# A change to a kernel

A Trainium2 kernel in Tile for eight cores. Each change is traced through the code before it is run; then its result is given, and at the end why.

## The inputs

From the reference program:

~~~python
D_MODEL = 2048
BATCH = 1
SEQ = 128
DEPTH = 1
DEC_BATCH = 1
DEC_SEQ = 512
PAST_LEN = 128
GRID_W = 64
N_MOD = 6
EPS = 1e-6
DN_HEADS = 8
DN_DK = 128
DN_DV = 128
DN_CHUNK = 64
CONV_K = 3
QK_W = DN_HEADS * DN_DK
V_W = DN_HEADS * DN_DV
GM_GROUPS = 8
GM_CH = 128
GM_WIDTH = GM_GROUPS * GM_CH
GM_CHUNK = 128
N_IN = 2 * QK_W + 2 * V_W + 4 * DN_HEADS + 2 * GM_WIDTH + 2 * D_MODEL
PEER_HEADS = 8
PEER_NKEYS = 128
PEER_EXPERTS = PEER_NKEYS * PEER_NKEYS
PEER_DKEY = 256
PEER_TOPK = 16
PEER_TOKEN_BLOCK = 128
kernel_name = "hybrid_deltanet_gmlp_peer_diffusion_step"
_drawn_inputs = setup_float32
def setup_float32(seed: int = 0) -> dict:
    key = jax.random.key(0)
    ks = jax.random.split(key, 32)
    f32 = jnp.float32
    L, D = DEPTH, D_MODEL
    nrm = lambda k, shape, scale: jax.random.normal(k, shape, f32) * scale
    dt = jnp.exp(jax.random.uniform(ks[11], (L, 2, DN_HEADS), f32, np.log(1e-3), np.log(1e-1)))
    return {
        'x_prompt': nrm(ks[0], (BATCH, SEQ, D), 1.0),
        'x_sample': nrm(ks[1], (DEC_BATCH, DEC_SEQ, D), 1.0),
        'state_delta': nrm(ks[2], (DEC_BATCH, DEPTH, 2, DN_HEADS, DN_DK, DN_DV), DN_DK ** -0.5),
        'c': nrm(ks[3], (DEC_BATCH, D), 1.0),
        'c_ctx': nrm(ks[4], (D,), 1.0),
        'w_mod': nrm(ks[5], (L, D, N_MOD * D), D ** -0.5),
        'b_mod': nrm(ks[6], (L, N_MOD * D), 0.02),
        'norm_mix': 1.0 + nrm(ks[7], (L, D), 0.02),
        'w_in': nrm(ks[8], (L, D, N_IN), D ** -0.5),
        'conv_w': nrm(ks[9], (L, CONV_K, 2 * QK_W + V_W), CONV_K ** -0.5),
        'dn_a_log': jnp.log(jax.random.uniform(ks[10], (L, 2, DN_HEADS), f32, 1.0, 16.0)),
        'dn_dt_bias': dt + jnp.log(-jnp.expm1(-dt)),
        'dn_norm': 1.0 + nrm(ks[12], (L, DN_DV), 0.02),
        'gm_norm': 1.0 + nrm(ks[13], (L, GM_WIDTH), 0.02),
        'gm_w_s': nrm(ks[14], (L, GM_GROUPS, GM_CHUNK, GM_CHUNK), GM_CHUNK ** -0.5),
        'gm_b_s': 1.0 + nrm(ks[15], (L, GM_GROUPS, GM_CHUNK), 0.02),
        'w_branch_a': nrm(ks[16], (L, V_W, D), V_W ** -0.5),
        'w_branch_b': nrm(ks[17], (L, GM_WIDTH, D), GM_WIDTH ** -0.5),
        'w_out': nrm(ks[18], (L, D, D), D ** -0.5),
        'norm_ffn': 1.0 + nrm(ks[19], (L, D), 0.02),
        'peer_w_query': nrm(ks[20], (L, D, PEER_HEADS, PEER_DKEY), D ** -0.5),
        'peer_sub_keys': nrm(ks[21], (L, PEER_HEADS, 2, PEER_NKEYS, PEER_DKEY // 2), (PEER_DKEY // 2) ** -0.5),
        'peer_u': nrm(ks[22], (L, PEER_EXPERTS, D), D ** -0.5),
        'peer_v': nrm(ks[23], (L, PEER_EXPERTS, D), PEER_HEADS ** -0.5),
        'norm_final': 1.0 + nrm(ks[24], (D,), 0.02),
    }
def setup_float32(seed=0):
    import zlib
    import numpy as np
    out = dict(_drawn_inputs(seed))
    spreads = {}
    factors = {'dn_norm': 22.505,
     'gm_norm': 20.016,
     'gm_b_s': 22.832,
     'norm_ffn': 10.89,
     'norm_final': 8.146}
    for name, (base, spread) in spreads.items():
        noise = np.random.default_rng([zlib.crc32(name.encode()), seed]).standard_normal(out[name].shape)
        drawn = base * np.exp(spread * noise) if base else spread * noise
        out[name] = __import__('jax').numpy.asarray(drawn.astype(out[name].dtype))
    for name, factor in factors.items():
        out[name] = (out[name] * factor).astype(out[name].dtype)
    return out
def setup_inputs():
    return {k: jnp.asarray(v).astype(jnp.bfloat16) for k, v in setup_float32(0).items()}
~~~

## The kernel

This version passes the check below. Parts that the changes do not touch are left out, as marked.

~~~python
import numpy as np
import ml_dtypes
import concourse.bass as bass
import concourse.tile as tile
from concourse import mybir
from concourse.kernels.custom_comms.mesh import tile_mesh_einops_device
DEBUG = False
F32 = mybir.dt.float32
BF = mybir.dt.bfloat16
U32 = mybir.dt.uint32
ACT = mybir.ActivationFunctionType
ALU = mybir.AluOpType
# ... lines 13 to 16 left out
def input_shard_spec():
    return {
        "x_prompt": (None, None, C8),
        "x_sample": (None, None, C8),
        "state_delta": (None, None, None, C8, None, None),
        "norm_mix": (None, C8),
        "norm_ffn": (None, C8),
        "norm_final": (C8,),
        "gm_norm": (None, C8),
        "gm_w_s": (None, C8, None, None),
        "gm_b_s": (None, C8, None),
        "dn_a_log": (None, None, C8),
        "dn_dt_bias": (None, None, C8),
        "w_branch_a": (None, None, C8),
        "w_branch_b": (None, None, C8),
        "w_out": (None, None, C8),
        "peer_w_query": (None, None, C8, None),
        "peer_sub_keys": (None, C8, None, None, None),
        "peer_u": (None, C8, None),
        "peer_v": (None, C8, None),
    }
def _pos_table():
    rows = 8
    r, col = np.meshgrid(np.arange(rows, dtype=np.float32), np.arange(64, dtype=np.float32), indexing="ij")
    freq = (1.0 / (np.float32(10000.0) ** (np.arange(512, dtype=np.float32) / np.float32(512)))).astype(np.float32)
    def enc(p):
        ang = p.reshape(-1, 1) * freq
        return np.concatenate([np.sin(ang), np.cos(ang)], axis=-1)
    return np.concatenate([enc(r), enc(col)], axis=-1).astype(np.float32)
def kernel(tc, ins, outs):
    nc = tc.nc
# ... lines 48 to 53 stand in the diff
            return
        d = nc.dram_tensor("dbg_" + name, list(shape), dt)
        if not isinstance(ap, (list, tuple)):
            nc.sync.dma_start(out=d[tuple(slice(None) for _ in shape)], in_=ap)
            return
        for h, (a, b) in enumerate(((0, 384), (384, 640))):
            nc.sync.dma_start(out=d[tuple(slice(None) for _ in shape[:-1]) + (slice(a, b),)], in_=ap[h])
    j = np.arange(128)
    ident = np.eye(128, dtype=np.float32)
    tu = (j[:, None] <= j[None, :]).astype(np.float32)
    tl = (j[:, None] >= j[None, :]).astype(np.float32)
    constf = np.concatenate([ident, tu, tl, np.ones((128, 128), np.float32)], axis=1)
    lv = []
    for lvl in range(7):
        b = 1 << lvl
        mf = ((j[None, :] // b) % 2 == 1) & (j[:, None] // b == j[None, :] // b - 1)
        lv.append(mf)
    masks = [m for m in lv] + [m.T for m in lv] + [tu, tl, -30000.0 * (1 - tu), -30000.0 * (1 - tl)]
    iota = np.broadcast_to(j[None, :].astype(np.float32), (128, 128))
# ... lines 73 to 76 left out
    cb_d = nc.inline_tensor(np.ascontiguousarray(constb), name="cb")
    pos_d = nc.inline_tensor(_pos_table(), name="posemb")
    hsel_d = nc.inline_tensor(np.ascontiguousarray(np.broadcast_to(np.eye(8, dtype=np.float32)[:, None, :], (8, 128, 8))), name="hsel")
    import contextlib
    es = contextlib.ExitStack()
    with es:
# ... lines 83 to 87 left out
        def iv():
            return ps.tile([128, 1024], F32, name="iv", tag="iv", bufs=2)
# ... lines 90 to 93 left out
        def sm(dt=F32):
            return ps.tile([128, 512 if dt == F32 else 1024], dt, name="sm", tag="sm", bufs=2)
# ... lines 96 to 99 left out
                tc, out, in_, repeat=repeat, rearrange=rearrange, sizes=sizes, replica_groups=GROUPS, stream=stream
            )
        d_ = nc.sync.dma_start
        cf = con.tile([128, 4, 128], F32, name="cf_s")
        cb = con.tile([128, 4, 128], BF, name="cb_s")
        hsel = con.tile([128, 8], F32, name="hsel_s")
        epsc = con.tile([128, 2], F32, name="epsc")
        mhalf = con.tile([128, 8], F32, name="mhalf")
        V.memset(mhalf[:], -0.5)
        V.memset(epsc[:, 0:1], EPS)
        identF, tuF, tlF, onesF = (cf[:, i, :] for i in range(4))
        identB, onesB, b128, iotaB = (cb[:, i, :] for i in range(4))
        p1s = contextlib.ExitStack()
        p1 = p1s.enter_context(tc.sbuf_pool(name="p1", bufs=1))
        p0s = contextlib.ExitStack()
        p0 = p0s.enter_context(tc.sbuf_pool(name="p0", bufs=1))
        def f640():
# ... lines 117 to 123 stand in the diff
        posb = p0.tile([128, 4, 256], F32, name="posb")
        xb = p0.tile([128, 5, 256], BF, name="xb")
        d_(out=posb[:], in_=pos_d[:, bass.ds(pid * 256, 256)].rearrange("(c p) d -> p c d", p=128))
        d_(out=xb[:, 1:5, :], in_=I["x_sample"][0].rearrange("(c p) d -> p c d", p=128))
        d_(out=xb[:, 0, :], in_=I["x_prompt"][0])
        crow = p0.tile([32, 128], BF, name="crow")
# ... lines 130 to 140 stand in the diff
            t = w8("wmod")
            d_(out=t[:], in_=wm[:, bass.ds(pid * 256 + i * 2048, 256)].rearrange("(k p) n -> p k n", p=128))
            return t
        wmods = {}
        wmods[1] = load_wmod(1)
        wmods[0] = load_wmod(0)
        wi = I["w_in"][0]
        def load_w(name, off, n, t=None):
            if t is None:
# ... lines 150 to 155 stand in the diff
        S.activation(junk[:], xb[:, 0, :], ACT.Square, accum_out=ss1[:, 0:1])
        for g in range(2):
            V.tensor_tensor(
                out=x0[:, 1 + 2 * g : 3 + 2 * g, :], in0=xb[:, 1 + 2 * g : 3 + 2 * g, :], in1=posb[:, 2 * g : 2 * g + 2, :], op=ALU.add
            )
            for c in (1 + 2 * g, 2 + 2 * g):
                S.activation(junk[:], x0[:, c, :], ACT.Square, accum_out=ss1[:, c : c + 1])
# ... lines 163 to 183 stand in the diff
            pst = fl()
            for m in range(2):
                for k in range(16):
                    T.matmul(
                        pst[:, m * 4 : m * 4 + 4],
                        lhsT=t[:, k, m * 128 : (m + 1) * 128],
                        rhs=cmat[:, k, :],
                        start=(k == 0),
                        stop=(k == 15),
# ... lines 193 to 199 stand in the diff
        x0T = [per.tile([128, 2, n], F32, name="x0T" + "AB"[h]) for h, n in enumerate((384, 256))]
        for m in range(2):
            pt = iv()
            for c in range(5):
                T.transpose(pt[:, c * 128 : (c + 1) * 128], x0[:, c, m * 128 : (m + 1) * 128], identF)
            for h, (a, b) in enumerate(HF):
                V.tensor_copy(x0T[h][:, m, :], pt[:, a:b])
        def rstd_cols(pool, ssg, n, nm, sqrt=False):
            sst = pool.tile([128, n], F32, name="sst" + nm)
            V.tensor_reduce(out=sst[:], in_=ssg[:].rearrange("p r c -> p c r"), axis=AX.X, op=ALU.add)
            S.activation(sst[:], sst[:], ACT.Sqrt, bias=epsc[:, 0:1], scale=1.0 / 2048)
            V.reciprocal(sst[:], sst[:])
            return sst
        def split(pool, col, n, nm):
            t = pool.tile([128, 2, n], BF, name="sp" + nm)
            V.tensor_copy(t[:, 0, :], col)
            V.tensor_tensor(out=t[:, 1, :], in0=col, in1=t[:, 0, :], op=ALU.subtract)
            return t
        def bcast_rows(dst, col, cs, rhs, extra=None):
            for n, c in enumerate(cs):
                o = dst[:, n * 128 : (n + 1) * 128]
                for q in range(2):
                    T.matmul(
                        o, lhsT=col[:, q, c : c + 1].broadcast_to([128, 128]), rhs=rhs,
                        start=(q == 0), stop=(q == 1 and extra is None),
                    )
                if extra is not None:
                    T.matmul(o, lhsT=identB, rhs=extra, start=False, stop=True)
        for i in (1, 0):
            do_mod(i)
# ... lines 230 to 236 stand in the diff
        hall = gab(per, lambda n: [128, 8, 2, n], "hall")
        def modulate(dst, x, rstd, cs, h, A, ish, pool, last=None):
            n = HF[h][1] - HF[h][0]
            rr = fl()
            bcast_rows(rr, rstd, cs, identB)
            for m in (1, 0):
                xn = last[m] if last is not None else pool.tile([128, 384], F32, name="xn", tag="xn", bufs=2)
                V.tensor_tensor(out=xn[:, 0:n], in0=x[h][:, m, :], in1=rr[:, 0:n], op=ALU.mult)
                for a, b, k in seg[h]:
                    if m == 0:
                        V.tensor_scalar(
                            out=dst[:, m, a:b], in0=xn[:, a:b], scalar1=A[:, m, k : k + 1], scalar2=modc[:, ish, m, k : k + 1],
                            op0=ALU.mult, op1=ALU.add,
                        )
                    else:
                        S.activation(
                            dst[:, m, a:b], xn[:, a:b], ACT.Identity, scale=A[:, m, k : k + 1], bias=modc[:, ish, m, k : k + 1]
                        )
# ... lines 255 to 298 stand in the diff
        wmods[2] = load_wmod(2)
        wmods[3] = load_wmod(3)
        def proj(W, c0, src, evac, nk=16):
            for h, (a, b) in enumerate(HF):
                pt = fl()
                n = b - a
                for k in range(nk):
                    rhs = src[h][:, k // 2, k % 2, :] if nk == 16 else src[h][:, k, :]
                    T.matmul(pt[:, 0:n], lhsT=W[:, k, c0 : c0 + 128], rhs=rhs, start=(k == 0), stop=(k == nk - 1))
                evac(pt[:, 0:n], h, a, b)
        def conv(W, s, dt):
            pre = f640()
            for a in (0, 129, 642):
                V.memset(pre[:, a : a + 1], 0.0)
            def ev(pt, h, a, b):
                if h == 0:
                    S.copy(pre[:, 1:129], pt[:, 0:128])
                    S.copy(pre[:, 130:386], pt[:, 128:384])
                else:
                    S.copy(pre[:, 386:642], pt)
            proj(W, 0, hall, ev)
            y = f640()[:, 0:641]
            V.tensor_scalar(out=y, in0=pre[:, 0:641], scalar1=cols[:, 14 + s : 15 + s], scalar2=None, op0=ALU.mult)
            V.scalar_tensor_tensor(
                out=y, in0=pre[:, 1:642], scalar=cols[:, 17 + s : 18 + s], in1=y, op0=ALU.mult, op1=ALU.add
            )
            V.scalar_tensor_tensor(
                out=y, in0=pre[:, 2:643], scalar=cols[:, 20 + s : 21 + s], in1=y, op0=ALU.mult, op1=ALU.add
# ... lines 327 to 330 left out
            V.scalar_tensor_tensor(out=o[:, 0:128], in0=th[:, 0:128], scalar=1.0, in1=y[:, 0:128], op0=ALU.add, op1=ALU.mult)
            V.scalar_tensor_tensor(
                out=o[:, 128:640], in0=th[:, 129:641], scalar=1.0, in1=y[:, 129:641], op0=ALU.add, op1=ALU.mult
            )
            return o[:, 0:640]
        cps2 = sm(BF)
        T.transpose(cps2[:, 0:15], rows[0:15, :], identB[0:15, 0:15])
        V.tensor_copy(cols[:, 14:29], cps2[:, 0:15])
        V.tensor_scalar(out=cols[:, 28:29], in0=cols[:, 28:29], scalar1=0.5, scalar2=None, op0=ALU.mult)
        kT = conv(wk, 1, BF)
        gp = sm()
        for c in range(5):
            h, o = (0, c) if c < 3 else (1, c - 3)
            for k in range(16):
                T.matmul(
                    gp[:, c * 32 : c * 32 + 32], lhsT=hall[h][:, k // 2, k % 2, o * 128 : (o + 1) * 128], rhs=wsm[:, k, :],
# ... lines 347 to 349 left out
        V.tensor_tensor(
            out=g32[:], in0=gp[:, 0:160].rearrange("p (a b) -> p a b", b=8),
            in1=hsel[:].unsqueeze(1).broadcast_to([128, 20, 8]), op=ALU.mult,
        )
        g4 = p1.tile([128, 5, 4], F32, name="g4")
        V.tensor_reduce(out=g4[:].rearrange("p c q -> p (c q)"), in_=g32[:], axis=AX.X, op=ALU.add)
        dtf = p1.tile([128, 2], F32, name="dtf")
        V.tensor_copy(dtf[:], dtb)
        ea = p1.tile([128, 2], F32, name="ea")
        S.activation(ea[:], alog, ACT.Exp)
# ... lines 360 to 362 left out
        V.tensor_scalar(out=beta[:], in0=beta[:], scalar1=0.5, scalar2=0.5, op0=ALU.mult, op1=ALU.add)
# ... lines 364 to 366 left out
        for d in range(2):
            V.tensor_scalar(out=za[:, d, :], in0=g4[:, :, 2 + d], scalar1=dtf[:, d : d + 1], scalar2=None, op0=ALU.add)
        V.scalar_tensor_tensor(out=zb[:], in0=za[:], scalar=-1.0, in1=za[:], op0=ALU.mult, op1=ALU.max)
        S.activation(zb[:], zb[:], ACT.Exp, scale=-1.0)
        S.activation(zb[:], zb[:], ACT.Ln, bias=1.0)
        V.tensor_scalar(out=za[:], in0=za[:], scalar1=0.0, scalar2=None, op0=ALU.max)
        V.tensor_tensor(out=za[:], in0=za[:], in1=zb[:], op=ALU.add)
# ... lines 374 to 377 left out
        gcp = sm()
# ... lines 379 to 385 left out
        kss = sm()
# ... lines 387 to 389 left out
        V.tensor_scalar(out=rsk[:], in0=kss[:, 0:5], scalar1=4.0 * EPS, scalar2=None, op0=ALU.add)
        G.tensor_tensor(out=rsk[:], in0=rsk[:], in1=mhalf[:, 0:5], op=ALU.pow)
        bk = p1.tile([128, 2, 5], F32, name="bk")
        V.tensor_tensor(out=bk[:], in0=beta[:], in1=rsk[:].unsqueeze(1).broadcast_to([128, 2, 5]), op=ALU.mult)
        def c5(t):
            return t.rearrange("p (c n) -> p c n", c=5)
        def b5(m):
            return m.unsqueeze(1).broadcast_to([128, 5, 128])
        def csl(c):
            return slice(c * 128, (c + 1) * 128)
        kk = iv()
        for c in range(5):
            T.matmul(kk[:, csl(c)], lhsT=kT[:, csl(c)], rhs=kT[:, csl(c)], start=True, stop=True)
        kks = p1.tile([128, 640], F32, name="kks")
        V.tensor_tensor(out=c5(kks[:]), in0=c5(kk[:, 0:640]), in1=rsk[:].unsqueeze(2).broadcast_to([128, 5, 128]), op=ALU.mult)
        NT, QT, qg, XT, X, vb, kdec, nkg, er, dec = [{} for _ in range(10)]
        ngc = p1.tile([128, 2, 5], F32, name="ngc")
        V.tensor_scalar(out=ngc[:], in0=gc[:, 0:2, :], scalar1=-1.0, scalar2=None, op0=ALU.mult)
        ggs = [split(p1, gg[:, d, :], 5, f"g{d}") for d in range(2)]
        bks = [split(p1, bk[:, d, :], 5, f"b{d}") for d in range(2)]
        for d in range(2):
            gr = iv()
            bcast_rows(gr, ggs[d], range(5), incl[d], nmask[d])
            dec[d] = p1.tile([128, 640], BF, name=f"dec{d}")
            for c in range(5):
                S.activation(dec[d][:, csl(c)], gr[:, csl(c)], ACT.Exp, bias=ngc[:, d, c : c + 1])
        for d in range(2):
            br = iv()
            bcast_rows(br, bks[d], range(5), identB)
            nt = f640()[:, 0:640]
            V.tensor_tensor(out=nt, in0=kks[:], in1=dec[d][:], op=ALU.mult)
            NT[d] = p1.tile([128, 640], BF, name=f"NT{d}")
# ... lines 422 to 427 stand in the diff
                T.transpose(pt[:, csl(c)], src[:, csl(c)], identB)
            t = p1.tile([128, 5, 128], BF, name=nm)
            if eng is S:
                S.copy(t[:].rearrange("p c d -> p (c d)"), pt[:, 0:640])
            else:
                V.tensor_copy(t[:].rearrange("p c d -> p (c d)"), pt[:, 0:640])
            return t
        egl = p1.tile([128, 2, 5], F32, name="egl")
        S.activation(egl[:], gc[:, 2:4, :], ACT.Exp)
        kdc = p1.tile([128, 2, 5], F32, name="kdc")
        V.tensor_tensor(out=kdc[:], in0=gc[:, 2:4, :], in1=gc[:, 0:2, :], op=ALU.subtract)
        S.activation(kdc[:], kdc[:], ACT.Exp)
        V.tensor_tensor(out=kdc[:], in0=kdc[:], in1=rsk[:].unsqueeze(1).broadcast_to([128, 2, 5]), op=ALU.mult)
        nbg = p1.tile([128, 2, 5], F32, name="nbg")
        S.activation(nbg[:], gc[:, 0:2, :], ACT.Exp)
        V.scalar_tensor_tensor(out=nbg[:], in0=nbg[:], scalar=-1.0, in1=bk[:], op0=ALU.mult, op1=ALU.mult)
        bh = p1.tile([128, 2, 5], F32, name="bh")
        V.tensor_scalar(out=bh[:], in0=beta[:], scalar1=0.5, scalar2=None, op0=ALU.mult)
# ... lines 446 to 500 stand in the diff
        S.activation(qsq[:], q_, ACT.Square)
        qs = sm()
        for c in range(5):
            T.matmul(qs[:, c : c + 1], lhsT=qsq[:, csl(c)], rhs=b128[:, 0:1], start=True, stop=True)
        rsq = p1.tile([128, 5], F32, name="rsq")
        V.tensor_scalar(out=rsq[:], in0=qs[:, 0:5], scalar1=4.0 * 128 * EPS, scalar2=None, op0=ALU.add)
        G.tensor_tensor(out=rsq[:], in0=rsq[:], in1=mhalf[:, 0:5], op=ALU.pow)
        qr = iv()
        bcast_rows(qr, split(p1, rsq[:], 5, "q"), range(5), identB)
        qT = p1.tile([128, 640], BF, name="qT")
        V.tensor_tensor(out=qT[:], in0=q_, in1=qr[:, 0:640], op=ALU.mult)
        kq = iv()
        for c in range(5):
            T.matmul(kq[:, csl(c)], lhsT=kT[:, csl(c)], rhs=qT[:, csl(c)], start=True, stop=True)
        kqs = p1c.tile([128, 640], F32, name="kqs")
        for c in range(5):
            S.activation(kqs[:, csl(c)], kq[:, csl(c)], ACT.Copy, scale=rsk[:, c : c + 1])
        for d in range(2):
            gr = iv()
            bcast_rows(gr, ggs[d], range(5), incl[d])
# ... lines 521 to 523 left out
            G.tensor_tensor(out=QT[d][:], in0=kqs[:], in1=dec[d][:], op=ALU.mult)
            qg[d] = p1c.tile([128, 640], BF, name=f"qg{d}")
            G.tensor_tensor(out=qg[d][:], in0=qT[:], in1=er[d][:], op=ALU.mult)
        WT, us, Wn, MT, vn, Sb, Sf = [{} for _ in range(7)]
        sfin = con.tile([128, 2, 128], BF, name="sfin")
        order = [[1, 2, 3, 4], [4, 3, 2, 1]]
        for d in range(2):
            lo = min(order[d][:3])
            pw = iv()
            for c in order[d][:3]:
                T.matmul(pw[:, csl(c - 1)], lhsT=XT[d][:, csl(c)], rhs=nkg[d][:, c, :], start=True, stop=True)
            Wn[d] = p1c.tile([128, 512], BF, name=f"Wn{d}")
            sl = slice((lo - 1) * 128, (lo + 2) * 128)
            S.copy(Wn[d][:, sl], pw[:, sl])
            pu = iv()
            for c in range(5):
                T.matmul(pu[:, csl(c)], lhsT=XT[d][:, csl(c)], rhs=vb[d][:, c, :], start=True, stop=True)
            us[d] = p1c.tile([128, 640], BF, name=f"us{d}")
            V.tensor_copy(us[d][:], pu[:, 0:640])
            pm = sm()
            for c in order[d][:3]:
                T.matmul(pm[:, csl(c - 1)], lhsT=Wn[d][:, csl(c - 1)], rhs=kdec[d][:, c, :], start=True, stop=True)
            MT[d] = p1c.tile([128, 512], BF, name=f"MT{d}")
            S.copy(MT[d][:, sl], pm[:, sl])
        for i in range(3):
            for d in range(2):
                c = order[d][i]
                sb = s0b[:, d, :] if i == 0 else Sb[d, i][:]
                if i == 0:
                    Sb[d, 0] = s0b[:, d, :]
                p_ = sm()
                T.matmul(p_[:, 0:128], lhsT=kdec[d][:, c, :], rhs=us[d][:, csl(c)], start=True, stop=False)
                T.matmul(p_[:, 0:128], lhsT=MT[d][:, csl(c - 1)], rhs=sb, start=False, stop=True)
                sprev = s0b[:, d, :] if i == 0 else Sf[d, i][:]
                Sb[d, i + 1] = p1c.tile([128, 128], BF, name=f"Sb{d}{i}")
                V.scalar_tensor_tensor(
                    out=Sb[d, i + 1][:], in0=sprev, scalar=egl[:, d, c : c + 1], in1=p_[:, 0:128], op0=ALU.mult, op1=ALU.add
                )
                if i < 2:
                    Sf[d, i + 1] = p1c.tile([128, 128], F32, name=f"Sf{d}{i}")
                    V.scalar_tensor_tensor(
                        out=Sf[d, i + 1][:], in0=sprev, scalar=egl[:, d, c : c + 1], in1=p_[:, 0:128], op0=ALU.mult, op1=ALU.add
                    )
        for d in range(2):
            pt = iv()
            for c in range(1, 5):
                T.matmul(pt[:, csl(c - 1)], lhsT=nkg[d][:, c, :], rhs=XT[d][:, csl(c)], start=True, stop=True)
            WT[d] = p1c.tile([128, 512], BF, name=f"WT{d}")
            S.copy(WT[d][:], pt[:, 0:512])
        for d in range(2):
            pv = iv()
            vn[d] = p1c.tile([128, 512], BF, name=f"vn{d}")
            for i in range(4):
                c = order[d][i]
                sl = csl(c - 1)
                sb = Sb[d, 0] if i == 0 else Sb[d, i][:]
                T.matmul(pv[:, sl], lhsT=XT[d][:, csl(c)], rhs=vb[d][:, c, :], start=True, stop=False)
# ... lines 581 to 583 left out
            else:
                S.copy(vn[d][:], pv[:, 0:512])
            pf = sm()
            T.matmul(pf[:, 0:128], lhsT=kdec[d][:, 0, :], rhs=us[d][:, 0:128], start=True, stop=True)
            V.tensor_copy(sfin[:, d, :], pf[:, 0:128])
        op_ = iv()
        for c in range(5):
            cs = csl(c)
            lst = []
            for d in range(2):
# ... lines 594 to 596 left out
                lst.append((vn[d][:, csl(c - 1)] if c else us[d][:, 0:128], QT[d][:, cs]))
# ... lines 598 to 603 left out
        ops = sm()
        for c in range(5):
            T.matmul(ops[:, c : c + 1], lhsT=osq[:, csl(c)], rhs=onesB[:, 0:1], start=True, stop=True)
        ors = p1c.tile([128, 5], F32, name="ors")
        V.tensor_scalar(out=ors[:], in0=ops[:, 0:5], scalar1=1.0 / 128, scalar2=EPS, op0=ALU.mult, op1=ALU.add)
        G.tensor_tensor(out=ors[:], in0=ors[:], in1=mhalf[:, 0:5], op=ALU.pow)
        orr = iv()
        bcast_rows(orr, split(p1c, ors[:], 5, "o"), range(5), identB)
        V.tensor_tensor(out=osb, in0=osb, in1=orr[:, 0:640], op=ALU.mult)
# ... lines 613 to 616 left out
        nc.sync.dma_start_transpose(out=UT0[:], in_=I["peer_u"][0, 0:512, :])
        sz = p1c.tile([128, 640], F32, name="sz")
        def ev_z(pt, h, a, b):
            th = p1c.tile([128, 384], F32, name="zth", tag="zth", bufs=2)
            S.activation(th[:, 0 : b - a], pt, ACT.Tanh, scale=0.5)
            V.scalar_tensor_tensor(out=sz[:, a:b], in0=th[:, 0 : b - a], scalar=1.0, in1=pt, op0=ALU.add, op1=ALU.mult)
# ... lines 623 to 634 left out
        V.tensor_reduce(out=sst2[:], in_=ssg2[:].rearrange("p r c -> p c r"), axis=AX.X, op=ALU.add)
        V.tensor_scalar(out=sst2[:], in0=sst2[:], scalar1=1.0 / 1024, scalar2=EPS, op0=ALU.mult, op1=ALU.add)
        G.tensor_tensor(out=sst2[:], in0=sst2[:], in1=mhalf[:, 0:5], op=ALU.pow)
        wst = p1c.tile([128, 128], BF, name="wst")
        pt = sm(BF)
        T.transpose(pt[:, 0:128], wsn, identB)
        V.tensor_copy(wst[:], pt[:, 0:128])
        mxp = iv()
        for c in range(5):
            V.tensor_scalar(out=gvTok[:, c, :], in0=gvTok[:, c, :], scalar1=sst2[:, c : c + 1], scalar2=None, op0=ALU.mult)
            T.matmul(mxp[:, csl(c)], lhsT=gvTok[:, c, :], rhs=wst[:], start=True, stop=True)
        mx = f640()[:, 0:640]
        V.scalar_tensor_tensor(
            out=c5(mx), in0=c5(mxp[:, 0:640]), scalar=cols[:, 27:28], in1=b5(bsrow), op0=ALU.mult, op1=ALU.add
# ... lines 649 to 657 left out
        for h, (a, b) in enumerate(HF):
            V.scalar_tensor_tensor(
                out=oT[h][:], in0=osb[:, a:b], scalar=cols[:, 28:29], in1=sz[:, a:b], op0=ALU.mult, op1=ALU.mult
# ... lines 661 to 668 left out
        d_(out=wb, in_=I["w_branch_b"][0].rearrange("(k p) n -> p k n", p=128))
        d_(out=wa, in_=I["w_branch_a"][0].rearrange("(k p) n -> p k n", p=128))
        wmods[4] = load_wmod(4)
        wo = w8("wo")
        d_(out=wo[:], in_=I["w_out"][0].rearrange("(k p) n -> p k n", p=128))
        wmods[5] = load_wmod(5)
        wqy = w8("wqy")
        d_(out=wqy[:], in_=I["peer_w_query"][0, :, 0].rearrange("(k p) n -> p k n", p=128))
        def gate(nm, W):
            tg[nm] = per.tile([128, 2, 640], BF, name="tg" + nm)
            for m in range(2):
                proj(W, m * 128, hall, lambda pt, h, a, b, m=m: S.activation(tg[nm][:, m, a:b], pt, ACT.Tanh, scale=0.5))
# ... lines 681 to 685 left out
        def ev_b(m):
            return lambda pt, h, a, b: V.scalar_tensor_tensor(
                out=tg["b"][:, m, a:b], in0=tg["b"][:, m, a:b], scalar=1.0, in1=pt, op0=ALU.add, op1=ALU.mult
# ... lines 689 to 691 left out
        V.tensor_scalar(out=modc[:, 2, :, :], in0=modc[:, 2, :, :], scalar1=0.5, scalar2=None, op0=ALU.mult)
        A2 = con.tile([128, 2, 2], F32, name="A2")
        for m in range(2):
            V.tensor_scalar(
                out=A2[:, m, :], in0=modc[:, 4, m, :], scalar1=1.0, scalar2=cols[:, 23 + m : 24 + m], op0=ALU.add, op1=ALU.mult
# ... lines 697 to 706 left out
        for h, (a, b) in enumerate(HF):
            n = b - a
            for m in range(2):
# ... lines 710 to 715 left out
                V.scalar_tensor_tensor(
                    out=ta[:, 0:n], in0=tg["a"][:, m, a:b], scalar=1.0, in1=pt[:, 0:n], op0=ALU.add, op1=ALU.mult
                )
                V.tensor_tensor(out=mg[h][:, m, :], in0=ta[:, 0:n], in1=tg["b"][:, m, a:b], op=ALU.add)
            coll(mall[h][:], mg[h][:], "a", repeat="R p m t -> S p R m t")
        def resid(dst, base, pt, m, i, h):
            for a, b, k in seg[h]:
                V.scalar_tensor_tensor(
                    out=dst[:, m, a:b], in0=pt[:, a:b], scalar=modc[:, i, m, k : k + 1], in1=base[:, m, a:b],
                    op0=ALU.mult, op1=ALU.add,
# ... lines 726 to 730 left out
        def col_sums(sq, pool, h, nm):
            pt = sm()
# ... lines 733 to 738 left out
            t = pool.tile([128, nch], F32, name="ssc" + nm)
            V.tensor_copy(t[:], pt[:, 0:nch])
            tg_ = pool.tile([128, 8, nch], F32, name="ssg" + nm)
# ... lines 742 to 760 left out
        for e in range(1, 4):
            nc.sync.dma_start_transpose(out=UT[e][:], in_=I["peer_u"][0, e * 512 : (e + 1) * 512, :])
# ... lines 763 to 773 left out
        d_(out=keyn[:], in_=I["peer_sub_keys"][0, 0].rearrange("h n k -> n h k"))
        kyT = p2.tile([128, 2, 128], BF, name="kyT")
        pt = sm(BF)
        for h in range(2):
            T.transpose(pt[:, h * 128 : (h + 1) * 128], keyn[:, h, :], identB)
# ... lines 779 to 781 left out
        for h, (a, b) in enumerate(HF):
            n = b - a
            for m in range(2):
                pt = iv()
# ... lines 786 to 790 left out
                S.copy(qq[h][:, m, :], pt[:, 0:n])
            for c in range(len(CH[h])):
                sc = p2.tile([128, 2, 128], F32, name="sc", tag="sc", bufs=3)
                scs.append(sc)
                pt = sm()
# ... lines 796 to 800 left out
                S.copy(sc[:].rearrange("p h n -> p (h n)"), pt[:, 0:256])
# ... lines 802 to 811 left out
        def top16(vals, oi, src, n, tag):
            w = p2.tile([128, n], F32, name=tag, tag=tag, bufs=1)
            V.max(out=vals[:, 0:8], in_=src)
            V.max_index(out=oi[:, 0:8], in_max=vals[:, 0:8], in_values=src)
            V.match_replace(out=w[:], in_to_replace=vals[:, 0:8], in_values=src, imm_value=-3.0e38)
# ... lines 817 to 821 left out
        for hh in range(2):
            cc = CH[hh]
            cr = slice(cc[0], cc[-1] + 1)
            for c in cc:
# ... lines 826 to 828 left out
                V.tensor_tensor(
                    out=cand[:], in0=tv[:, c, 0, :].unsqueeze(2).broadcast_to([128, 16, 16]),
                    in1=tv[:, c, 1, :].unsqueeze(1).broadcast_to([128, 16, 16]), op=ALU.add,
# ... lines 832 to 837 left out
            for h in range(2):
                for c in cc:
                    oh = p2.tile([128, 16, 16], F32, name="oh", tag="cand", bufs=1)
                    V.tensor_tensor(
                        out=oh[:], in0=iotaB[:, 0:16].unsqueeze(1).broadcast_to([128, 16, 16]),
                        in1=abf[:, h, c, :].unsqueeze(2).broadcast_to([128, 16, 16]), op=ALU.is_equal,
                    )
                    V.tensor_tensor(
                        out=oh[:], in0=oh[:], in1=tif[:, c, h, :].unsqueeze(1).broadcast_to([128, 16, 16]), op=ALU.mult
                    )
                    with nc.allow_low_precision("exact small integers"):
                        V.tensor_reduce(out=ijg[:, c, h, :], in_=oh[:], axis=AX.X, op=ALU.add)
            nch = len(cc)
            V.tensor_tensor(out=ex[:, cr], in0=best[:, cr], in1=best[:, cr, 0:1].broadcast_to([128, nch, 16]), op=ALU.subtract)
            S.activation(ex[:, cr], ex[:, cr], ACT.Exp)
            V.tensor_reduce(out=exs[:, cr], in_=ex[:, cr], axis=AX.X, op=ALU.add)
            V.reciprocal(exs[:, cr], exs[:, cr])
            V.tensor_tensor(
                out=ijg[:, cr, 2, :], in0=ex[:, cr], in1=exs[:, cr].unsqueeze(2).broadcast_to([128, nch, 16]), op=ALU.mult
# ... lines 857 to 859 left out
            for v in range(3):
                pt = sm(BF)
                for i, c in enumerate(cc):
                    T.transpose(pt[0:16, csl(i)], ijg[:, c, v, :], identB)
# ... lines 864 to 869 left out
            for t0 in range(0, nt, 4):
                pt = sm()
# ... lines 872 to 881 left out
                S.copy(Gs[hh][:, :, t0 : t0 + 4].rearrange("p i t -> p t i"), pt[:, 0:512].rearrange("p (t i) -> p t i", i=128))
# ... lines 883 to 902 left out
        for d0, w in ((0, 256), (256, 256), (512, 512), (1024, 512), (1536, 512)):
            vv = w8("vv") if w == 256 else p2b.tile([128, 16, 512], BF, name="vw", tag="ut", bufs=3)
            d_(out=vv[:], in_=I["peer_v"][0, :, d0 : d0 + w].rearrange("(e p) n -> p e n", p=128))
            vvs += [(vv, q) for q in range(0, w, 128)]
        pieces = [(0, 0, (0, 1, 2)), (1, 0, (3,)), (1, 128, (4,))]
        for pi, (h, o, cc) in enumerate(pieces):
            nch = len(cc)
            n = nch * 128
            if h == 0:
                ys = p2b.tile([128, 16, n], BF, name="ysA", tag="ga", bufs=2)[:]
                yr = per.tile([128, 8, 2, n], BF, name="yrA", tag="ga", bufs=2)
                of = per.tile([128, 8, nch, 256], BF, name="ofA", tag="ga", bufs=2)
            else:
                if pi == 1:
                    ysB = p2b.tile([128, 2, 16, n], BF, name="ysB", tag="gb", bufs=2)
                ys = ysB[:, pi - 1]
                yr = p3.tile([128, 8, 2, n], BF, name=f"yr{pi}")
                of = per.tile([128, 8, nch, 256], BF, name=f"of{pi}", tag="gb", bufs=2)
            for dt_ in range(16):
# ... lines 922 to 927 left out
                S.copy(ys[:, dt_, :], pt[:, 0:n])
            coll(yr[:], ys, "a", rearrange="R p (S m) t -> S p R m t")
# ... lines 930 to 933 left out
            tp = [iv() for _ in range(2)]
            for m in range(2):
                pt = sm()
                for r in range(8):
                    T.matmul(pt[:, 0:n], lhsT=identB, rhs=yr[:, r, m, :], start=(r == 0), stop=(r == 7))
                for a, b, k in sg_:
                    V.scalar_tensor_tensor(
                        out=xf[:, m, a:b], in0=pt[:, a:b], scalar=modc[:, 5, m, k : k + 1], in1=x1[h][:, m, o + a : o + b],
                        op0=ALU.mult, op1=ALU.add,
                    )
                S.activation(xfq[:, m, :], xf[:, m, :], ACT.Square)
                V.tensor_scalar(out=xf[:, m, :], in0=xf[:, m, :], scalar1=cols[:, 25 + m : 26 + m], scalar2=None, op0=ALU.mult)
                for c in range(nch):
                    T.transpose(tp[m][:, csl(c)], xf[:, m, csl(c)], identF)
                V.tensor_copy(oz[:, :, m, :], tp[m][:, 0:n].rearrange("p (c d) -> p c d", d=128))
            pt = sm()
            for c in range(nch):
                for m in range(2):
                    T.matmul(pt[:, c : c + 1], lhsT=xfq[:, m, csl(c)], rhs=onesB[:, 0:1], start=(m == 0), stop=(m == 1))
# ... lines 953 to 958 left out
            for i, c in enumerate(cc):
                V.tensor_scalar(out=of[:, :, i, :], in0=of[:, :, i, :], scalar1=rstd3[:, i : i + 1], scalar2=None, op0=ALU.mult)
                dst = outs[0][0] if c == 0 else outs[1][0, (c - 1) * 128 : c * 128, :]
                nc.sync.dma_start(out=dst.rearrange("p (r n) -> p r n", r=8), in_=of[:, :, i, :])
~~~

## The check

Each version is built for the chip and then run in the instruction-level simulator with its race detector on. The run must end, and the outputs must be finite and agree with the reference within bounds. A version can fail by a data race, a semaphore race, a deadlock, NaN or inf, wrong values, a read of memory that it has not written, or a refusal by the build. The simulator fills memory that was never written with NaN and refuses most reads of bytes that still belong to an earlier tile. Tile gives a tile its slot at its first write; tiles of one tag take their slots in the order in which the code first writes them, while other ready work may be reordered; a deadlock over slots is found when the kernel is built.

## Change 1, to the kernel above

~~~diff
--- before.py
+++ after.py
@@ -48,6 +48,7 @@
     V, S, G, T = nc.vector, nc.scalar, nc.gpsimd, nc.tensor
     I = {k: v for k, v in ins.items()}
     pid = nc.sync.partition_id()
+    gpid = nc.gpsimd.partition_id()
     dbg = {}
     def dump(name, ap, shape, dt):
         if not DEBUG:
@@ -117,7 +118,8 @@
             return p1.tile([128, 643], F32, name="f640", tag="f640", bufs=5)
         def w8(name):
             return per.tile([128, 16, 256], BF, name=name, tag="w8", bufs=3)
-        chl = p1.tile([32, 2, 128], BF, name="chl", tag="w4", bufs=3)
+        chi = p1.tile([32, 128], BF, name="chi", tag="w4", bufs=3)
+        clo = p1.tile([32, 128], BF, name="clo", tag="cb2", bufs=1)
         ssg1 = p0.tile([128, 8, 5], F32, name="ssg1")
         hmA = p1.tile([128, 2, 384], BF, name="hmA", tag="w4", bufs=3)
         hmB = p1.tile([128, 2, 256], BF, name="hmB", tag="w4", bufs=3)
@@ -130,11 +132,10 @@
         d_(out=crow[0:16, :], in_=I["c_ctx"].rearrange("(k p) -> k p", p=128))
         d_(out=crow[16:32, :], in_=I["c"].rearrange("o (k p) -> (o k) p", p=128))
         d_(out=cb[:], in_=cb_d[:, 0:512].rearrange("p (a b) -> p a b", b=128))
-        rowa = p0.tile([14, 128], BF, name="rowa")
+        rowa = p0.tile([7, 256], BF, name="rowa")
         bm = I["b_mod"][0].rearrange("(i n) -> i n", n=2048)
-        for m in range(2):
-            d_(out=rowa[6 * m : 6 * m + 6, :], in_=bm[:, bass.ds(pid * 256 + m * 128, 128)])
-        d_(out=rowa[12:14, :], in_=I["norm_mix"].rearrange("o (m p) -> (o m) p", p=128))
+        d_(out=rowa[0:6, :], in_=bm[:, bass.ds(pid * 256, 256)])
+        d_(out=rowa[6:7, :], in_=I["norm_mix"][:, :])
         d_(out=cf[:], in_=cf_d[:, :].rearrange("p (a b) -> p a b", b=128))
         wm = I["w_mod"][0]
         def load_wmod(i):
@@ -150,6 +151,17 @@
                 t = w8(name) if n == 256 else p1.tile([128, 16, n], BF, name=name, tag="w4", bufs=3)
             d_(out=t[:], in_=wi[:, bass.ds(pid * n + off, n)].rearrange("(k p) n -> p k n", p=128))
             return t
+        g_ = nc.gpsimd.dma_start
+        lt = p1.tile([128, 520], BF, name="lt")
+        rows = lt[0:15, 0:128]
+        dtb, alog = lt[:, 512:514], lt[:, 514:516]
+        wsn, bsrow = lt[:, 256:384], lt[:, 384:512]
+        cw = I["conv_w"][0]
+        g_(out=rows[0:9, :], in_=cw.rearrange("t (s c) -> (t s) c", c=1024)[:, bass.ds(gpid * 128, 128)])
+        g_(out=rows[9:11, :], in_=I["norm_ffn"].rearrange("o (m p) -> (o m) p", p=128))
+        g_(out=rows[11:13, :], in_=I["norm_final"].rearrange("(m p) -> m p", p=128))
+        g_(out=rows[13:14, :], in_=I["gm_norm"][:, :])
+        g_(out=rows[14:15, :], in_=I["dn_norm"][:, :])
         x0 = p0.tile([128, 5, 256], F32, name="x0")
         junk = p1.tile([128, 256], F32, name="junk")
         ss1 = p0.tile([128, 5], F32, name="ss1")
@@ -163,21 +175,33 @@
         V.tensor_copy(x0[:, 0, :], xb[:, 0, :])
         coll(ssg1[:], ss1[:], "a", repeat="R p c -> S p R c")
         csil = p0.tile([32, 128], F32, name="csil")
-        chi, clo = chl[:, 0, :], chl[:, 1, :]
         S.activation(csil[:], crow[:], ACT.Tanh, scale=0.5)
         V.scalar_tensor_tensor(out=csil[:], in0=csil[:], scalar=1.0, in1=crow[:], op0=ALU.add, op1=ALU.mult)
         V.tensor_scalar(out=csil[:], in0=csil[:], scalar1=0.5, scalar2=None, op0=ALU.mult)
-        V.tensor_copy(chi, csil[:])
-        V.tensor_tensor(out=clo, in0=csil[:], in1=chi, op=ALU.subtract)
+        V.tensor_copy(chi[:], csil[:])
+        V.tensor_tensor(out=clo[:], in0=csil[:], in1=chi[:], op=ALU.subtract)
         cps = sm(BF)
-        T.transpose(cps[:, 0:32], chi, identB[0:32, 0:32])
-        T.transpose(cps[:, 32:64], clo, identB[0:32, 0:32])
-        T.transpose(cps[:, 64 : 64 + 14], rowa[0:14, :], identB[0:14, 0:14])
+        T.transpose(cps[:, 0:32], chi[:], identB[0:32, 0:32])
+        T.transpose(cps[:, 32:64], clo[:], identB[0:32, 0:32])
+        for m in range(2):
+            T.transpose(cps[:, 64 + 8 * m : 71 + 8 * m], rowa[:, m * 128 : (m + 1) * 128], identB[0:7, 0:7])
         wk = load_w("wk", 1024, 128)
+        cb2 = p1.tile([128, 18, 128], BF, name="cb2", tag="cb2", bufs=1)
+        d_(out=cb2[:], in_=cb_d[:, 512:2816].rearrange("p (a b) -> p a b", b=128))
+        lvm = [[cb2[:, d * 7 + l, :] for l in range(7)] for d in range(2)]
+        incl = [cb2[:, 14, :], cb2[:, 15, :]]
+        nmask = [cb2[:, 16, :], cb2[:, 17, :]]
+        g_(out=hsel[:], in_=hsel_d[bass.ds(gpid, 1), :, :].rearrange("o p c -> (o p) c"))
+        g_(out=dtb, in_=I["dn_dt_bias"].rearrange("o a b -> o (a b)").broadcast_to([128, 2]))
+        g_(out=alog, in_=I["dn_a_log"].rearrange("o a b -> o (a b)").broadcast_to([128, 2]))
+        s0b = p1.tile([128, 2, 128], BF, name="s0b")
+        g_(out=s0b[:], in_=I["state_delta"][0, 0, :, 0].rearrange("d k v -> k d v"))
+        g_(out=wsn, in_=I["gm_w_s"][0, 0])
+        g_(out=bsrow, in_=I["gm_b_s"][0].broadcast_to([128, 128]))
         cmat = con.tile([128, 16, 4], BF, name="cmat")
         V.tensor_copy(cmat[:].rearrange("p k a -> p a k"), cps[:, 0:64].rearrange("p (a k) -> p a k", k=16))
         cols = con.tile([128, 32], F32, name="cols")
-        V.tensor_copy(cols[:, 0:14], cps[:, 64 : 64 + 14])
+        V.tensor_copy(cols[:, 0:14].rearrange("p (m i) -> p m i", m=2), cps[:, 64:80].rearrange("p (m i) -> p m i", m=2)[:, :, 0:7])
         modc = con.tile([128, 6, 2, 2], F32, name="modc")
         def do_mod(i):
             t = wmods[i]
@@ -193,7 +217,7 @@
                     )
             for m in range(2):
                 V.tensor_scalar(
-                    out=modc[:, i, m, :], in0=pst[:, m * 4 : m * 4 + 2], scalar1=cols[:, 6 * m + i : 6 * m + i + 1],
+                    out=modc[:, i, m, :], in0=pst[:, m * 4 : m * 4 + 2], scalar1=cols[:, 7 * m + i : 7 * m + i + 1],
                     scalar2=None, op0=ALU.add,
                 )
                 V.tensor_tensor(out=modc[:, i, m, :], in0=modc[:, i, m, :], in1=pst[:, m * 4 + 2 : m * 4 + 4], op=ALU.add)
@@ -230,7 +254,7 @@
         A1 = con.tile([128, 2, 2], F32, name="A1")
         for m in range(2):
             V.tensor_scalar(
-                out=A1[:, m, :], in0=modc[:, 1, m, :], scalar1=1.0, scalar2=cols[:, 12 + m : 13 + m], op0=ALU.add, op1=ALU.mult
+                out=A1[:, m, :], in0=modc[:, 1, m, :], scalar1=1.0, scalar2=cols[:, 7 * m + 6 : 7 * m + 7], op0=ALU.add, op1=ALU.mult
             )
         rstd1 = split(p0, rstd_cols(p0, ssg1, 5, "1")[:], 5, "1")
         seg = [[(0, 128, 0), (128, 384, 1)], [(0, 256, 1)]]
@@ -255,44 +279,17 @@
         for h, hm in enumerate((hmA, hmB)):
             last = None
             if h:
-                last = [p1.tile([128, 384], F32, name="xnl", tag=t, bufs=1) for t in ("lt", "cb2")]
+                last = [p1.tile([128, 384], F32, name="xnl", tag="lt", bufs=1), p0.tile([128, 384], F32, name="xnm")]
             modulate(hm, x0T, rstd1, CH[h], h, A1, 0, p0, last)
             coll(hall[h][:], hm[:], "a", repeat="R p m t -> S p R m t")
-        for _ in range(2):
-            pt = iv()
-            for r in range(9):
-                T.matmul(pt[:, 0:512], lhsT=identB, rhs=cb[:].rearrange("p a b -> p (a b)"), start=True, stop=True)
+        pt = iv()
+        for r in range(14):
+            T.matmul(pt[:, 0:384], lhsT=identB, rhs=hmA[:, r % 2, :], start=True, stop=True)
         dump("hall", [hall[0][:], hall[1][:]], [128, 8, 2, 640], BF)
         p0s.close()
         p1c = p1s.enter_context(tc.sbuf_pool(name="p1c", bufs=1))
-        lt = p1.tile([128, 1024], BF, name="lt", tag="lt", bufs=1)
-        wsm = lt[:, 0:512].rearrange("p (k n) -> p k n", n=32)
-        d_(out=wsm, in_=wi[:, 4096:4128].rearrange("(k p) n -> p k n", p=128))
-        rows = lt[0:16, 512:640]
-        cw = I["conv_w"][0]
-        for tap in range(3):
-            d_(
-                out=rows[3 * tap : 3 + 3 * tap, :],
-                in_=cw[tap].rearrange("(s c) -> s c", c=1024)[:, bass.ds(pid * 128, 128)],
-            )
-        d_(out=hsel[:], in_=hsel_d[bass.ds(pid, 1), :, :].rearrange("o p c -> (o p) c"))
-        dtb, alog = lt[:, 640:642], lt[:, 642:644]
-        d_(out=dtb, in_=I["dn_dt_bias"].rearrange("o a b -> o (a b)").broadcast_to([128, 2]))
-        d_(out=alog, in_=I["dn_a_log"].rearrange("o a b -> o (a b)").broadcast_to([128, 2]))
-        d_(out=rows[9:11, :], in_=I["norm_ffn"].rearrange("o (m p) -> (o m) p", p=128))
-        d_(out=rows[11:13, :], in_=I["norm_final"].rearrange("(m p) -> m p", p=128))
-        d_(out=rows[13:14, :], in_=I["gm_norm"][:, :])
-        d_(out=rows[14:15, :], in_=I["dn_norm"][:, :])
-        cb2 = p1.tile([128, 18, 128], BF, name="cb2", tag="cb2", bufs=1)
-        d_(out=cb2[:], in_=cb_d[:, 512:2816].rearrange("p (a b) -> p a b", b=128))
-        lvm = [[cb2[:, d * 7 + l, :] for l in range(7)] for d in range(2)]
-        incl = [cb2[:, 14, :], cb2[:, 15, :]]
-        nmask = [cb2[:, 16, :], cb2[:, 17, :]]
-        s0b = p1.tile([128, 2, 128], BF, name="s0b", tag="s0b", bufs=1)
-        d_(out=s0b[:], in_=I["state_delta"][0, 0, :, 0].rearrange("d k v -> k d v"))
-        wsn, bsrow = lt[:, 644:772], lt[:, 772:900]
-        d_(out=wsn, in_=I["gm_w_s"][0, 0])
-        d_(out=bsrow, in_=I["gm_b_s"][0].broadcast_to([128, 128]))
+        wsm = p1.tile([128, 16, 32], BF, name="wsm", tag="lt", bufs=1)
+        d_(out=wsm[:], in_=wi[:, 4096:4128].rearrange("(k p) n -> p k n", p=128))
         wv = load_w("wv", 2048, 128)
         wq = load_w("wq", 0, 128)
         wga = load_w("wga", 6176, 256)
@@ -422,6 +419,45 @@
             V.tensor_tensor(out=NT[d][:], in0=nt, in1=br[:, 0:640], op=ALU.mult)
         def half(t, b, s):
             return t.rearrange("p (n two b) -> p two n b", two=2, b=b)[:, s]
+        for d in range(2):
+            ct = p1.tile([128, 640], BF, name="ct", tag="ct", bufs=4)
+            V.tensor_tensor(out=c5(ct[:]), in0=c5(NT[d][:]), in1=b5(lvm[d][0]), op=ALU.mult)
+            XT[d] = p1.tile([128, 640], BF, name=f"XT{d}")
+            V.tensor_tensor(out=c5(XT[d][:]), in0=b5(identB), in1=c5(ct[:]), op=ALU.subtract)
+            pt = iv()
+            for c in range(5):
+                T.matmul(pt[:, csl(c)], lhsT=ct[:, csl(c)], rhs=identB, start=True, stop=True)
+            X[d] = p1.tile([128, 640], BF, name=f"X{d}")
+            V.tensor_tensor(out=c5(X[d][:]), in0=b5(identB), in1=c5(pt[:, 0:640]), op=ALU.subtract)
+        for l in range(1, 7):
+            b = 1 << l
+            for d in range(2):
+                ct = p1.tile([128, 640], BF, name="ct", tag="ct", bufs=4)
+                (V if l < 3 else G).tensor_tensor(out=c5(ct[:]), in0=c5(NT[d][:]), in1=b5(lvm[d][l]), op=ALU.mult)
+                yp = iv()
+                for c in range(5):
+                    T.matmul(yp[:, csl(c)], lhsT=ct[:, csl(c)], rhs=X[d][:, csl(c)], start=True, stop=True)
+                ys = p1.tile([128, 640], BF, name="ys", tag="ys", bufs=2)
+                S.copy(ys[:], yp[:, 0:640])
+                zt = sm()
+                for c in range(5):
+                    T.matmul(
+                        zt[:, c * 64 : c * 64 + 64], lhsT=ys[:, csl(c)], rhs=half(XT[d][:, csl(c)], b, 1 - d), start=True, stop=True
+                    )
+                if l < 6:
+                    z_ = sm()
+                    for c in range(5):
+                        T.matmul(
+                            z_[:, c * 64 : c * 64 + 64], lhsT=XT[d][:, csl(c)], rhs=half(ys[:, csl(c)], b, d), start=True, stop=True
+                        )
+                    V.tensor_tensor(
+                        out=half(X[d][:], b, d), in0=half(X[d][:], b, d), in1=z_[:, 0:320].rearrange("p (n b) -> p n b", b=b),
+                        op=ALU.subtract,
+                    )
+                V.tensor_tensor(
+                    out=half(XT[d][:], b, 1 - d), in0=half(XT[d][:], b, 1 - d),
+                    in1=zt[:, 0:320].rearrange("p (n b) -> p n b", b=b), op=ALU.subtract,
+                )
         def tok_major(src, nm, eng):
             pt = ps.tile([128, 1024], BF, name="flb", tag="fl", bufs=2)
             for c in range(5):
@@ -446,55 +482,10 @@
         kTok = tok_major(kT, "kTok", S)
         vTok = tok_major(conv(wv, 2, BF), "vTok", S)
         for d in range(2):
-            vb[d] = p1.tile([128, 5, 128], BF, name=f"vb{d}")
-            kdec[d] = p1.tile([128, 5, 128], BF, name=f"kdec{d}")
-            nkg[d] = p1.tile([128, 5, 128], BF, name=f"nkg{d}")
-            for c in range(5):
-                for dst, src, sc in ((nkg, kTok, nbg), (vb, vTok, bh)):
-                    V.tensor_scalar(
-                        out=dst[d][:, c, :], in0=src[:, c, :], scalar1=sc[:, d, c : c + 1], scalar2=None, op0=ALU.mult
-                    )
-            G.tensor_tensor(
-                out=kdec[d][:], in0=kTok[:], in1=kdc[:, d, :].unsqueeze(2).broadcast_to([128, 5, 128]), op=ALU.mult
-            )
-        for d in range(2):
-            ct = p1.tile([128, 640], BF, name="ct", tag="ct", bufs=4)
-            V.tensor_tensor(out=c5(ct[:]), in0=c5(NT[d][:]), in1=b5(lvm[d][0]), op=ALU.mult)
-            XT[d] = p1.tile([128, 640], BF, name=f"XT{d}")
-            V.tensor_tensor(out=c5(XT[d][:]), in0=b5(identB), in1=c5(ct[:]), op=ALU.subtract)
-            pt = iv()
-            for c in range(5):
-                T.matmul(pt[:, csl(c)], lhsT=ct[:, csl(c)], rhs=identB, start=True, stop=True)
-            X[d] = p1.tile([128, 640], BF, name=f"X{d}")
-            V.tensor_tensor(out=c5(X[d][:]), in0=b5(identB), in1=c5(pt[:, 0:640]), op=ALU.subtract)
-        for l in range(1, 7):
-            b = 1 << l
-            for d in range(2):
-                ct = p1.tile([128, 640], BF, name="ct", tag="ct", bufs=4)
-                (V if l < 3 else G).tensor_tensor(out=c5(ct[:]), in0=c5(NT[d][:]), in1=b5(lvm[d][l]), op=ALU.mult)
-                yp = iv()
-                for c in range(5):
-                    T.matmul(yp[:, csl(c)], lhsT=ct[:, csl(c)], rhs=X[d][:, csl(c)], start=True, stop=True)
-                ys = p1.tile([128, 640], BF, name="ys", tag="ys", bufs=2)
-                S.copy(ys[:], yp[:, 0:640])
-                zt = sm()
-                for c in range(5):
-                    T.matmul(
-                        zt[:, c * 64 : c * 64 + 64], lhsT=ys[:, csl(c)], rhs=half(XT[d][:, csl(c)], b, 1 - d), start=True, stop=True
-                    )
-                if l < 6:
-                    z_ = sm()
-                    for c in range(5):
-                        T.matmul(
-                            z_[:, c * 64 : c * 64 + 64], lhsT=XT[d][:, csl(c)], rhs=half(ys[:, csl(c)], b, d), start=True, stop=True
-                        )
-                    V.tensor_tensor(
-                        out=half(X[d][:], b, d), in0=half(X[d][:], b, d), in1=z_[:, 0:320].rearrange("p (n b) -> p n b", b=b),
-                        op=ALU.subtract,
-                    )
-                V.tensor_tensor(
-                    out=half(XT[d][:], b, 1 - d), in0=half(XT[d][:], b, 1 - d),
-                    in1=zt[:, 0:320].rearrange("p (n b) -> p n b", b=b), op=ALU.subtract,
+            for dst, src, sc, nm in ((nkg, kTok, nbg, "nkg"), (vb, vTok, bh, "vb"), (kdec, kTok, kdc, "kdec")):
+                dst[d] = p1.tile([128, 5, 128], BF, name=f"{nm}{d}")
+                G.tensor_tensor(
+                    out=dst[d][:], in0=src[:], in1=sc[:, d, :].unsqueeze(2).broadcast_to([128, 5, 128]), op=ALU.mult
                 )
         q_ = conv(wq, 0, F32)
         qsq = p1.tile([128, 640], BF, name="qsq", tag="sqq", bufs=2)
~~~

### Trace

1. The hunks in diff order.
- `gpid` is added, a partition id on the Pool queue.
- `chl` is split into `chi` (tag "w4") and `clo` (tag "cb2", bufs=1).
- `rowa` goes from [14,128] to [7,256], with two DMAs in place of three.
- `lt` becomes [128,520] BF, allocated early from `p1` with `name="lt"` and no `tag`. Its views are `rows`, `dtb`, `alog`, `wsn`, `bsrow`, filled by `g_` DMAs.
- The cps transposes are rewritten. `cb2`, `hsel`, `dtb`, `alog`, `s0b`, `wsn`, `bsrow` are loaded early. `cols[:, 0:14]` changes layout, with indices `7*m+i` in do_mod and `7*m+6` in A1.
- `last` becomes xnl (tag "lt") and xnm (p0). The filler matmuls read `hmA`. `wsm` becomes its own tile with tag "lt".
- The triangular solve moves ahead of `tok_major`. nkg and vb move to GpSimd, one instruction each.

2. rowa and cols. `rowa[0:6]` takes `bm[:, pid*256 : +256]`, and row 6 takes the 256-wide local norm_mix. For m=0 the transpose reads [7,128] and writes cps columns 64..70; for m=1 it writes 72..78. The Trainium skill's PSUM page says a 2-byte transpose writes slots in pairs and an odd count zeroes the half-word after the last element. Those are columns 71 and 79, and both starts are even. The copy takes `[:, :, 0:7]` of the two groups of 8, so neither zeroed column is read. `cols[7m+i]` is b_mod for i<6, and `cols[7m+6]` is norm_mix. The readers use exactly these indices, so this is consistent.

3. conv rows. `cw` is [3,3072]; viewed as (t s) with c=1024 it has 9 rows, row 3t+s. The old loop filled `rows[3*tap + s]`, the same numbering. Rows 9..14 are written by the next four DMAs, so the later `rows[0:15, :]` transpose reads only written rows. The views in `lt` are 0:128, 256:384, 384:512, 512:514, 514:516: disjoint and below 520.

4. Tag "cb2". First writes in order are `clo` (the subtract), then `cb2` (a DMA on the sync queue). clo's last reader is `T.transpose(cps[:, 32:64], clo[:], ...)`, traced before the cb2 DMA. It needs crow and `cb`, both issued earlier on that queue. Could `cb2` wait on something behind itself? The chain is csil, chi, clo, transpose, and none of these needs a DMA issued after cb2. The old xnl tile in this tag has moved to p0 as xnm, so nothing else wants the slot.

5. Tag "w4", three slots, first writes in order: chi, wk, hmA, hmB, then wv and wq. hmB takes chi's slot, freed by the cps transpose. wv can take hmA's slot after the collective and the 14 filler matmuls; those read hmA, which modulate wrote. The filler is 384 fp32 = 1536 bytes, within one bank. wq follows hmB's collective. No cycle here.

6. Tag "lt". Three tiles are in question:
- `lt = p1.tile([128, 520], BF, name="lt")`
- `p1.tile([128, 384], F32, name="xnl", tag="lt", bufs=1)`
- `wsm = p1.tile([128, 16, 32], BF, name="wsm", tag="lt", bufs=1)`

Which tag does the first get? A tile without a tag takes its name as the tag, so that loop tiles share slots. Variable and name are both `lt`, so either reading gives "lt". The printed code is consistent with that rule: untagged tiles kept alive together are given distinct names, such as `name=f"dec{d}"` and `name="sp" + nm`. `p1` is opened with bufs=1, so the first tile also asks for one buffer. All three therefore belong to one tag with one slot. In the old code `lt` had this tag explicitly but was allocated after xnl was finished.

7. The order of first writes in this tag. First is `g_(out=rows[0:9, :], ...)` into `lt`, before x0 is built. Second is xnl, inside `modulate(hmB, ..., last)` at h=1, m=0: `V.tensor_tensor(out=xn[:, 0:n], ...)` with xn = last[0]. Third is wsm's DMA. So xnl can be placed only once `lt` is released, after all accesses to its views.

8. When is `lt` released? Readers of its views:
- `rows` by the cps2 transpose, and `dtb`, `alog` by `V.tensor_copy(dtf[:], dtb)` and `S.activation(ea[:], alog, ...)`. These read only early data, though they are traced after h=1.
- `wsn` by `T.transpose(pt[:, 0:128], wsn, identB)`, near the gMLP section.
- `bsrow` by `V.scalar_tensor_tensor(out=c5(mx), in0=c5(mxp[:, 0:640]), ..., in1=b5(bsrow), ...)`.

The last needs mxp, made from `gvTok[:, c, :]`. gvTok's first write is in left-out lines, so its data chain is not printed in full. Can another reader settle it? `wsn`'s transpose writes `sm(BF)`, tag "sm" with two slots taken in code order. An earlier taker is `gp = sm()`, whose matmuls read `hall[h]` for c up to 4, so h=1 included, and `wsm[:, k, :]`. hall[1] is gathered from hmB, and hmB[:, 0, :] is computed from xnl. Hence the wsn transpose cannot get its PSUM slot until xnl has been written and read.

9. The cycle is therefore: xnl waits for `lt`'s slot; `lt` waits for the wsn transpose and the mx instruction; the wsn transpose comes after gp in the "sm" rotation; gp waits for hall[1]; hall[1] waits for hmB; hmB waits for xnl. wsm adds a second link, since gp also needs wsm, queued third on the same slot. Could reordering escape it? First writes within a tag keep code order, so neither xnl before `lt` nor wsn's `sm` before gp's is open. One slot, three holders, no exit.

10. Remaining places. xnm in p0 is [128,384] F32, written at m=1 before being read. nkg, vb and kdec on GpSimd have only SBUF operands (kTok, vTok and broadcasts of nbg, bh, kdc), as GpSimd, kept out of PSUM, needs. The solve reads NT, lvm and identB, all written earlier, and uses no `f640` slot, so its move leaves that rotation intact. `hsel` indexes [8,128,8] with gpid on the Pool queue, the same row as before.

11. Weighing. Values, indices and PSUM use hold up. The fault met first is the one-slot "lt" tag, taken early by a tile that lives to the gMLP stage, while xnl and wsm need the slot in between. It holds on every schedule and is met at build time, when slots are assigned. The only doubt is whether an untagged tile really shares with an explicit tag of that name. The forecast is a deadlock over slots.

Verdict before the run: it deadlocks (chance of passing: 10 in 100).

### Result

The version deadlocked.

~~~text
concourse.bass_interp.DeadlockException: Deadlock detected!
Tile xnl_318 (needed by I-327, InstTensorTensor from kernel.py::268) is waiting for a slot of tag 'lt' of pool 'p1' (bufs=1); all of that tag's slots are held by lt_142.
Tile wq_358 (needed by I-359, InstDMACopy from kernel.py::152) is waiting for a slot of tag 'w4' of pool 'p1' (bufs=3); all of that tag's slots are held by hmB_124, wk_177, wv_356.
If the tiles on a line above must be live at the same time, raise bufs= for their tag or give some of them another tag.
Core 0, ins I-328, InstTensorScalarPtr from kernel.py::271 deadlocked waiting for instruction I-327, InstTensorTensor from kernel.py::268 to complete in instruction I-328
Core 0, ins I-333, InstRemoteDMABroadcastHostgenTriggerAnt from custom_comms/mesh.py::144 deadlocked waiting for instruction I-328, InstTensorScalarPtr from kernel.py::271 to complete in instruction I-333
Core 0, ins I-334, InstRemoteWaitInc from custom_comms/mesh.py::156 deadlocked waiting for instruction I-333, InstRemoteDMABroadcastHostgenTriggerAnt from custom_comms/mesh.py::144 to complete in instruction I-334
Core 0, ins I-355, InstDMACopy from kernel.py::292 deadlocked waiting for instruction I-327, InstTensorTensor from kernel.py::268 to start in instruction I-355
Core 0, ins I-361, InstDMACopy from kernel.py::152 deadlocked waiting for instruction I-359, InstDMACopy from kernel.py::152 to start in instruction I-361
Core 0, ins I-363, InstDMACopy from kernel.py::143 deadlocked waiting for instruction I-361, InstDMACopy from kernel.py::152 to start in instruction I-363
Core 0, ins I-365, InstDMACopy from kernel.py::143 deadlocked waiting for instruction I-363, InstDMACopy from kernel.py::143 to start in instruction I-365
Core 0, ins I-394, InstMatmult from kernel.py::304 deadlocked waiting for instruction I-333, InstRemoteDMABroadcastHostgenTriggerAnt from custom_comms/mesh.py::144 to complete in instruction I-394
[cut]
~~~

## Trying a fix

Steps 6 to 9 found this fault: `lt_142` holds the one slot of tag 'lt' while xnl_318 (I-327) waits. The wq_358 line is its consequence: hmB_124 keeps a 'w4' slot because its send, I-333, awaits I-328. Both later users of the tag need other slots: xnl and `wsm`.

~~~diff
--- before.py
+++ after.py
@@ -280,5 +280,5 @@
             last = None
             if h:
-                last = [p1.tile([128, 384], F32, name="xnl", tag="lt", bufs=1), p0.tile([128, 384], F32, name="xnm")]
+                last = [p1.tile([128, 384], F32, name="xnl", tag="f640", bufs=5), p0.tile([128, 384], F32, name="xnm")]
             modulate(hm, x0T, rstd1, CH[h], h, A1, 0, p0, last)
             coll(hall[h][:], hm[:], "a", repeat="R p m t -> S p R m t")
@@ -289,5 +289,5 @@
         p0s.close()
         p1c = p1s.enter_context(tc.sbuf_pool(name="p1c", bufs=1))
-        wsm = p1.tile([128, 16, 32], BF, name="wsm", tag="lt", bufs=1)
+        wsm = p1.tile([128, 16, 32], BF, name="wsm", tag="ct", bufs=4)
         d_(out=wsm[:], in_=wi[:, 4096:4128].rearrange("(k p) n -> p k n", p=128))
         wv = load_w("wv", 2048, 128)
~~~

`lt` keeps its slot alone. The 1536 bytes of xnl fit an 'f640' slot of 2572, and it is finished before the projections need `hall`; the 1024 bytes of `wsm` fit a 'ct' slot of 1280, read by `gp` before the solve. No tag grows, and 'lt' shrinks to 1040 bytes. The risks are a left-out user of either tag, the added p0 tile xnm, and a race that the deadlock hid. These seem smaller than the case for passing. Chance of passing: 80 in 100.

The patched version passed the check.

The pass confirms that the shared slot was the only fault the check met, and that the early loads can stay; the patched version was not run on a chip. It cures the fault and keeps the whole change. The cause's "Both later users of the tag need other slots" is too strong: a separate tag for `lt` alone would also break the cycle. In return, one slot each of 'f640' and 'ct' is taken earlier by `xnl` and `wsm`.

## Why change 1 failed

The rule that decides the case: a tile without a tag still falls under a default tag, and a one-slot tag is held until its tile's last access. The first half shows in the message, which lists the untagged tile as the holder; the second is how Tile assigns slots. The original kernel gave `lt` the same tag, but wrote it after `xnl` was finished, so the slot was already free.

On a chip. The build stops while the instructions are being ordered, so no program exists and nothing reaches a chip.

The trace in hindsight. Steps 6 to 9 decided it: one slot shared by three tiles, and the chain that runs back to the `wsn` transpose. The 'w4' holders in the message match the order in step 5. Step 11's doubt, whether an untagged tile shares with an explicit tag of its name, is settled by the message; whether the variable or `name=` sets the tag stays open, since both are `lt`. Step 8 set aside the `gvTok` chain in left-out lines and did not rest on it.

To carry over. When a tile loses its `tag=` and is first written earlier, check whether its default tag, from its variable or `name=`, still equals a one-slot tag that other tiles must pass through before the tile's last access.
